# A change to a kernel

A Trainium2 kernel in raw Bass. Each change is traced through the code before it is run; then its result is given, and at the end why.

## The inputs

From the reference program:

~~~python
D_MODEL = 1024
BATCH = 1
SEQ = 512
DEPTH = 2
N_A_LAYERS = DEPTH // 2
N_B_LAYERS = DEPTH - N_A_LAYERS
SSM_EXPAND = 2
D_INNER = SSM_EXPAND * D_MODEL
SSM_HEAD_DIM = 64
SSM_HEADS = D_INNER // SSM_HEAD_DIM
SSM_GROUPS = 4
SSM_STATE = 128
CONV_WIDTH = 4
CHUNK = 256
CONV_DIM = D_INNER + 2 * SSM_GROUPS * SSM_STATE
SSM_IN_DIM = D_INNER + CONV_DIM + SSM_HEADS
MLA_HEADS = 16
QK_NOPE = 64
QK_ROPE = 32
V_HEAD = 64
Q_LORA = 384
KV_LORA = 256
ROPE_BASE = 10000.0
Q_BLOCK = 128
MLA_IN_DIM = Q_LORA + MLA_HEADS * V_HEAD
EPS = 1e-6
DEPTH_2 = 1
GRID_W = 64
CTX_LEN = 256
HEAD_DIM = 128
N_Q_HEADS = 8
N_KV_HEADS = 2
Q_PER_KV = N_Q_HEADS // N_KV_HEADS
ROPE_THETA = 10000.0
GLA_HEADS = 4
GLA_DK = D_MODEL // (2 * GLA_HEADS)
GLA_DV = D_MODEL // GLA_HEADS
GLA_GATE_RANK = 16
GLA_GATE_NORM = 16.0
GLA_CHUNK = 64
D_FF = 4 * D_MODEL
N_CTX_GROUPS = 6
D_IN = int(sum(IN_SIZES))
IN_OFFSETS = tuple(int(o) for o in np.cumsum(IN_SIZES)[:-1])
_drawn_inputs = setup_inputs
def setup_inputs(seed=0):
    out = dict(first_inputs(seed))
    for name, value in second_inputs(seed + 1).items():
        if name != "x":
            out[name + "_2"] = value
    return out
def setup_inputs(seed=0):
    import zlib
    import numpy as np
    out = dict(_drawn_inputs(seed))
    spreads = {}
    factors = {'g_pre': 4.94,
     'ssm_conv_b': 5.26,
     'ssm_g_out': 7.669,
     'kv_g_in': 8.0,
     'kv_g_latent': 8.0,
     'mla_g_q': 8.0,
     'g_final': 5.455,
     'ctx_2': 3.895,
     'c_ctx_2': 3.172,
     'norm1_2': 8.0,
     'q_norm_2': 8.0,
     'k_norm_2': 8.0,
     'w_gk_fwd_2': 5.293,
     'b_gk_fwd_2': 27.152,
     'w_gk_bwd_2': 4.656,
     'b_gk_bwd_2': 24.318,
     'gla_norm_2': 26.761,
     'norm2_2': 17.282,
     'ssm_D': 3.173}
    for name, (base, spread) in spreads.items():
        noise = np.random.default_rng([zlib.crc32(name.encode()), seed]).standard_normal(out[name].shape)
        drawn = base * np.exp(spread * noise) if base else spread * noise
        out[name] = jnp.asarray(drawn.astype(out[name].dtype))
    for name, factor in factors.items():
        out[name] = (out[name] * factor).astype(out[name].dtype)
    return out
~~~

## The kernel

This version passes the check below. Parts that the changes do not touch are left out, as marked.

~~~python
import numpy as np
import concourse.bass as bass
from concourse import mybir
from concourse.alu_op_type import AluOpType as ALU
from contextlib import ExitStack, contextmanager
F32 = mybir.dt.float32
F32R = mybir.dt.float32r
BF16 = mybir.dt.bfloat16
I32 = mybir.dt.int32
U8 = mybir.dt.uint8
ACT = mybir.ActivationFunctionType
AX = mybir.AxisListType
P = 128
T = 512
# ... lines 15 to 30 left out
MH = 16
NOPE, ROPE, VH = 64, 32, 64
QK = NOPE + ROPE
QL, KVL = 384, 256
QLC, KVC = QL // P, KVL // P
QUAD = 4
CTX = 256
TA = T + CTX
HD = 128
KVH, QH, QPK = 2, 8, 4
# ... lines 41 to 43 left out
GLH, DK, DV = 4, 128, 256
# ... lines 45 to 49 left out
GK_COL = AV_COL + KVH * HD
GV_COL = GK_COL + GLH * DK
LR_COL = GV_COL + GLH * DV
AQ_COL = LR_COL + 32
GQ_COL = AQ_COL + QH * HD
GO_COL = GQ_COL + GLH * DK
# ... lines 56 to 69 left out
ADA_W = 4
# ... lines 71 to 156 left out
        self.eng, self.sem, self.n, self.base = eng, sem, 0, 0
# ... lines 158 to 168 left out
def _build(nc, ins, out):
    KB = 1024
    ctx = ExitStack()
    with ctx:
# ... lines 173 to 175 left out
        def at(name, shape, dtype, offset):
            size = int(np.prod(shape[1:])) * mybir.dt.size(dtype)
            assert offset + size <= SLAB, (name, offset + size)
            return nc.alloc_sbuf_tensor_at(name, shape, dtype, offset=base + offset)
# ... lines 180 to 189 left out
        def sem(name):
            if name not in sems:
                sems[name] = ctx.enter_context(nc.semaphore(name))
            return sems[name]
        fixed = Region(0, 155 * KB)
# ... lines 195 to 201 left out
        ch = fixed("ch", [P, DC, CTX], F32R)
        ctx_f = at("ctx_f", [P, DC, CTX], F32, fixed.at - DC * CTX * 4)
# ... lines 204 to 206 left out
        cl = fixed("cl", [P, DC, CTX], F32R)
# ... lines 208 to 212 left out
        norm_ln_at = fixed.at
# ... lines 214 to 226 left out
        gain1 = fixed("gain1", [P, DC, 2])
        gain2 = fixed("gain2", [P, DC])
        gain1_final = fixed("gain1_final", [P, DC])
# ... lines 230 to 239 stand in the diff
        dcol = fixed("dcol", [P, NH // 2])
        ps = ctx.enter_context(nc.psum_tensor("ps", [P, 8, T], F32))
        def bank(n, parts=slice(0, P), cols=slice(0, T)):
            return ps[parts, n, cols]
        HEAD_BANKS = ((2, 3), (4, 5))
        ARENA, ARENA_END = 155 * KB, 208 * KB
        after = Region(ARENA_END, SLAB)
# ... lines 247 to 251 left out
        rot = r("rot", [P, 2, T])
# ... lines 253 to 255 left out
        acc_free = [sem("acc_free0"), sem("acc_free1")]
# ... lines 257 to 275 left out
        ACC0 = {}
# ... lines 277 to 292 left out
        def following(stage, n, ahead=2):
# ... lines 294 to 296 left out
            while n >= per * trips:
                n -= per * trips
                at_ = names.index(stage) + 1
# ... lines 300 to 318 left out
        def unit_source(stage, i, n):
# ... lines 320 to 334 left out
            if stage == "mla_in":
# ... lines 336 to 338 left out
                at_ = k * P + (QL if what == "gate" else 0)
# ... lines 340 to 357 left out
            if stage == "gla":
                kind, h, c = GLA_UNITS[n]
                at_ = {"k": GK_COL + h * DK, "q": GQ_COL + h * DK, "v": GV_COL + h * DV + c * P, "g": GO_COL + h * DV + c * P}[kind]
# ... lines 361 to 398 left out
        CW = W0 + W1
# ... lines 400 to 404 left out
        for name, a in (("bl", b_at + 8 * T * 4), ("cl", cl_at)):
            r2 = Region(a, a + 4 * T * 4)
# ... lines 407 to 411 left out
        r2 = Region(b_at + 4 * T * 4, b_at + 8 * T * 4)
        xdt = r2("xdt", [P, TT, GH * HP])
        r2 = Region(b_at + 12 * T * 4, b_at + 16 * T * 4)
        xw = r2("xw", [P, 2, GH * HP])
        r2 = Region(dt_at, ARENA_END)
        dt_u, dt_e, dt_l, dt_v, dt_a, dt_w, dt_t = (r2(f"dt_{k}", [32, T]) for k in "uelvawt")
# ... lines 418 to 420 left out
        r2 = Region(ARENA_END, rope_at)
        turn, red, red2 = (r2(name, [P, T]) for name in ("turn", "red", "red2"))
        r2 = Region(norm_v_at, norm_v_at + 3 * T * 4)
        part_f, part_b, ones_row = r2("part_f", [32, T]), r2("part_b", [32, T], BF16), r2("ones_row", [32, SSM_CHUNK])
# ... lines 425 to 430 left out
        SEEN = [(t + 1) * P for t in range(TT)]
        SEEN_AT = [sum(SEEN[:t]) for t in range(TT)]
        raw_at = r.at
        probs = r("probs", [P, 2, sum(SEEN)])
        probs_t = [r("probs_t0", [P, TT, T]), at("probs_t1", [P, TT, T], F32, norm_sq_at)]
        keys = [at(f"keys{s}", [P, MH // 2, T], F32, keys_at + s * DC * T * 4) for s in range(2)]
        queries = [at(f"queries{s}", [P, 3, T], F32, b_at + (s * DC + 5) * T * 4) for s in range(2)]
        r2 = Region(raw_at, ARENA_END)
        ckv_raw = r2("ckv_raw", [P, KVC, T])
        cq_raw = r2("cq_raw", [P, QLC, T])
        kr_raw = r2("kr_raw", [ROPE, T])
        kr = r2("kr", [ROPE, T])
        x_rstd = r2("x_rstd", [P, T])
        def load_unit(sp, stage, i, n):
            s, size = slot(stage, n), UNITS[stage][3][n]
            src = unit_source(stage, i, n)
            sp.wait_ge(lo_ready, low_count(stage, i, n, -LOW_PIECES))
            here(sp)
            sp.dma_start(flat(raw, s, size, src.shape[1]), src).then_inc(raw_loaded[s], 16)
        def load_ada(act, m):
# ... lines 451 to 456 left out
            src = ada[:, 2 * pair:2 * pair + 2, block * (ADA_W * P):(block + 1) * (ADA_W * P)]
            act.dma_start(ada_raw[m % 3][:], src).then_inc(ada_loaded[m % 3], 16)
# ... lines 459 to 467 left out
        def by_head(stage, s):
            size, widths = UNITS[stage][3][0], (NOPE, P - NOPE) if stage == "mla_kv" else (NOPE, ROPE)
            n, at_ = size // sum(widths), 0
            source = flat(raw, s, size).rearrange("p (n c) -> p n c", n=n)
            for w in widths:
                part = slice(n * at_, n * (at_ + w))
# ... lines 474 to 477 left out
        def split_low(pool, stage, i, n):
# ... lines 479 to 486 left out
            for at_ in range(0, size, piece):
                part = slice(at_, min(at_ + piece, size))
                nc.gpsimd.tensor_tensor(wl[:, s, part], raw[:, s, part], wh[:, s, part].bitcast(F32),
                                        ALU.subtract).then_inc(lo_ready, LOW_PIECES * (part.stop - part.start) // size)
        def split_high(act, stage, i, n, size=None):
# ... lines 492 to 499 left out
            nc.scalar.activation(flat(wh, s, size), flat(raw, s, size), ACT.Copy).then_inc(hi_ready, 1)
# ... lines 501 to 521 left out
        def accumulate(dst, w_hi, w_lo, x_hi, x_lo, before=None, ks=None, low=None):
# ... lines 523 to 532 left out
        def project(dst, stage, n, x_hi, x_lo, k, m, cols=None, before=None, ks=None, low=None):
            s, cols = slot(stage, n), cols or slice(0, m)
# ... lines 535 to 552 left out
        def norm_pe_summed(pe, name, src, b=NORM_BANK):
            pe.wait_ge(norm_sq_ready, NORM_AT[name][1] + 1)
            nc.tensor.matmul(bank(b), ones[:], src, start=True, stop=True).then_inc(norm_sq_used, 1)
        SQUARED_AT = {"mla": 0, "final": DC, "norm2": 2 * DC}
        SUMMED_AT = {"mla": 0, "final": DC + 1, "norm2": 2 * DC + 3}
        def square_chunk(act, name, src, s, gain=None):
# ... lines 559 to 564 left out
        def sum_chunk(dve, name, c, s, kinds=1):
            dve.wait_ge(sem("chunk_summed"), c + (SUMMED_AT[name] + 1))
            dve.wait_ge(sem("chunk_squared"), c + (SQUARED_AT[name] + 1))
            nc.vector.tensor_tensor(norm_v[:, 1:1 + kinds], norm_v[:, 1:1 + kinds], norm_sq[:, s:s + kinds],
                                    ALU.add).then_inc(sem("chunk_summed"), 1)
# ... lines 570 to 572 left out
        def norm_squares(act, name, src, n=T, after=None, before=None, count=None):
            _, sq, _, c, _ = NORM_AT[name]
            for j in range(sq, sq + (count or c)):
# ... lines 576 to 581 left out
                nc.scalar.activation(norm_sq[:, j % 2, 0:n], src(j - sq), ACT.Square).then_inc(norm_sq_ready, 1)
# ... lines 583 to 591 left out
        def norm_act(act, name, src, width, n=T, after=None, b=NORM_BANK, eps=EPS, dst=rstd[:]):
# ... lines 593 to 604 left out
        def norm_dve(dve, name, src, gain, hi, lo, shift=None, n=T, at_=0, count=None):
# ... lines 606 to 608 left out
            for j in range(c + 1):
# ... lines 610 to 616 left out
                if j:
                    dve.wait_ge(norm_v_ready, w)
                    dve.wait_ge(norm_hi, w)
                    nc.vector.scalar_tensor_tensor(lo(j - 1), norm_v[:, (w - 1) % 3, 0:n],
                                                   0.0 if shift is None else shift(j - 1), hi(j - 1).bitcast(F32),
                                                   ALU.add, ALU.subtract).then_inc(norm_lo, 1)
        def gained_high(act, hi, c, gain):
            nc.scalar.activation(hi[:, c], resid[:, c], ACT.Identity, scale=V(gain + c)).then_inc(norm_hi, 1)
        def gained_low(dve, hi, lo, c, gain, count):
            dve.wait_ge(norm_hi, NORM_AT["mla"][2] + count + 1)
            nc.vector.scalar_tensor_tensor(lo[:, c], resid[:, c], V(gain + c), hi[:, c].bitcast(F32), ALU.mult,
                                           ALU.subtract).then_inc(norm_lo, 1)
        def norm_chunk(eng, name, at_=0):
            return lambda k: eng.wait_ge(norm_lo, NORM_AT[name][2] + at_ + k + 1)
# ... lines 631 to 834 left out
        def act_start(act):
# ... lines 836 to 838 left out
            for c in range(DC):
                act.wait_ge(sem("x_turned"), c + 1)
                nc.scalar.activation(resid[:, c], bank(3 + c % 2), ACT.Copy).then_inc(sem("x_copied"), 1)
# ... lines 842 to 848 left out
        def act_mamba(act):
# ... lines 850 to 855 left out
            def take_conv(stage, i, g, n):
# ... lines 857 to 861 left out
                nc.scalar.activation(conv_in[:, n, PAD:PAD + T], bank(n % 2), ACT.Copy).then_inc(acc_free[n % 2], 1)
                split_ahead(act, stage, i, n)
            def take_ctx(c):
                act.wait_ge(sem("ctx_turned"), c // 2 + 1)
                nc.scalar.activation(ctx_f[:, c:c + 2].rearrange("p c t -> p (c t)"), bank(CTX_BANKS[c // 2]), ACT.Copy).then_inc(sem("ctx_copied"), 1)
# ... lines 867 to 894 left out
            def heads(g):
                for h in range(GH):
# ... lines 897 to 899 left out
                    for j in range(4):
                        k, cols = j // 2, (slice(0, W0), slice(W0, CW))[j % 2]
# ... lines 902 to 921 left out
            def high(g, p):
                act.wait_ge(sem("gv_ready"), g * 4 + p + 1)
                nc.scalar.activation(bh[:, normed_at(g) + p], norm_v[:, p % 3], ACT.Copy).then_inc(sem("ghi_ready"), 1)
# ... lines 925 to 931 left out
            for g in range(GROUPS - 1):
# ... lines 933 to 935 left out
                nc.scalar.activation(zs[:, 0], bank(0), ACT.Copy).then_inc(acc_free[0], 1)
# ... lines 937 to 988 left out
        def dve_start(dve):
# ... lines 990 to 1005 left out
            nc.vector.tensor_tensor(norm_sq[:, 0].rearrange("p (t n) -> p t n", n=P), ident[:].unsqueeze(1).broadcast_to([P, TT, P]),
                                    norm_v[:, 1, 0:TT].unsqueeze(2).broadcast_to([P, TT, P]), ALU.mult).then_inc(norm_sq_ready, 1)
# ... lines 1008 to 1014 left out
        def dve_mamba(dve):
# ... lines 1016 to 1020 left out
            nc.vector.tensor_scalar(dt_u[:], bank(1, slice(0, NH)), ssm_a[:, 0:1], None, ALU.add).then_inc(acc_free[1], 1)
# ... lines 1022 to 1027 left out
            for k in range(2):
                c = slice(k * SSM_CHUNK, (k + 1) * SSM_CHUNK)
                nc.vector.tensor_tensor_scan(cum[:, c], ones_row[:], dt_a[:, c], 0.0, ALU.mult, ALU.add).then_inc(sem("cum_ready"), 1)
# ... lines 1031 to 1091 left out
            def heads_in(g):
                nc.vector.tensor_copy(head_b[:], rows_b[:, g * GH:(g + 1) * GH].unsqueeze(2).broadcast_to([3 * NH, GH, P])).then_inc(sem("heads_in"), 1)
# ... lines 1094 to 1125 left out
            def take_modulation(phase):
# ... lines 1127 to 1130 left out
                nc.vector.tensor_tensor(mod[:, phase * n:(phase + 1) * n], sums, bias, ALU.add).then_inc(sem("mod_taken"), 1)
# ... lines 1132 to 1150 left out
            def heads(g):
                def take(pair):
                    dve.wait_ge(sem("y_ready"), g * 4 + pair + 1 + AHEAD)
                    nc.vector.scalar_tensor_tensor(xs[:, pair], xs[:, pair], dcol[:, g * 4 + pair:g * 4 + pair + 1], bank(6 + pair % 2),
                                                   ALU.mult, ALU.add).then_inc(sem("y_taken"), 1)
# ... lines 1156 to 1172 left out
            def sum_squares(g, parts):
                for p in parts:
# ... lines 1175 to 1177 left out
                    nc.vector.tensor_tensor(norm_sq[:, 0], norm_sq[:, 0], norm_sq[:, 1] if p == 1 else norm_v[:, p - 2],
                                            ALU.add).then_inc(sem("gsq_summed"), 1)
            def normed(g, between=None):
# ... lines 1181 to 1183 left out
                for p in range(5):
# ... lines 1185 to 1192 left out
                    if p:
                        dve.wait_ge(sem("ghi_ready"), g * 4 + p)
                        nc.vector.tensor_tensor(bl[:, normed_at(g) + p - 1], norm_v[:, (p - 1) % 3], bh[:, normed_at(g) + p - 1].bitcast(F32),
                                                ALU.subtract).then_inc(sem("glo_ready"), 1)
                dve.wait_ge(sem("glo_ready"), g * 4 + 4)
            def output(stage, i, n0, w, halves=(0, 1)):
                for c in halves:
                    dve.wait_ge(*((unit_done, unit(stage, i, n0 + w) + 1 + CREDIT) if c else
                                  (sem("half_done"), 4 * (i if stage == "ssm" else GROUPS - 1) + w + 1)))
                    nc.vector.tensor_tensor(resid[:, 2 * w + c], resid[:, 2 * w + c], bank(c), ALU.add).then_inc(acc_free[c], 1)
# ... lines 1203 to 1240 left out
            def last_of_group(c):
                dve.wait_ge(*((unit_done, unit("ssm", GROUPS - 2, 13) + 1 + CREDIT) if c else (sem("half_done"), 4 * (GROUPS - 1))))
                nc.vector.tensor_tensor(resid[:, 6 + c], resid[:, 6 + c], bank(c), ALU.add).then_inc(acc_free[c], 1)
            normed(GROUPS - 1, last_of_group)
            dve.wait_ge(sem("mod_taken"), CTX_BLOCKS // 2)
            for a in range(2):
                st(nc.vector.scalar_tensor_tensor(gain1[:, :, a], mod[:, DC:2 * DC, a], 1.0, V(V_N1, DC), ALU.add, ALU.mult))
# ... lines 1248 to 1257 left out
            done(dve, 2, 1 + ACC0["mla_in"][1], acc_free[1])
        MLA_SCALE = QK ** -0.5
        HALVES = list(range(16, 32)) + list(range(16))
# ... lines 1261 to 1266 stand in the diff
                pe.wait_ge(acc_free[n % 2], ACC0["mla_in"][n % 2] + n // 2 + 1)
                x, m = ((bh, bl) if what in ("kv", "rope") else (ah, al)), (ROPE if what == "rope" else P)
                project(bank(n % 2, slice(0, m)), "mla_in", n, chunk(x[0]), chunk(x[1]), DC, m,
# ... lines 1270 to 1272 left out
                elif n == 2:
                    pe.wait_ge(norm_rstd, 2 * NORM_AT["ctx"][0] - 1)
                    pe.wait_ge(norm_sq_ready, NORM_AT["ctx"][1] + DC + 1)
                    nc.tensor.matmul(bank(NORM_BANK)[:, 0:CTX], ones[:], norm_v[:, 2, 0:CTX], start=True, stop=True).then_inc(norm_sq_used, 1)
                elif n == 9:
                    norm_pe(pe, "cq")
                elif n == 10:
                    norm_pe(pe, "ckv")
            def project_kv(u):
                s, m = slot("mla_kv", u), KVC * QUAD * NOPE
# ... lines 1283 to 1303 left out
            def project_q(u, piece):
                s, m = slot("mla_q", u), QLC * QUAD * NOPE
                part, cols = (slice(m, m + QLC * P), slice(0, P)) if piece == 0 else (slice(0, m), slice((piece - 1) * P, piece * P))
# ... lines 1307 to 1311 left out
                accumulate(bank(b), [vh[:, k, cols] for k in range(QLC)], [vl[:, k, cols] for k in range(QLC)],
# ... lines 1313 to 1315 left out
            def scores(h):
                u, j = divmod(h, QUAD)
                pe.wait_ge(sem("k_roped"), 2 * u + 2)
                pe.wait_ge(sem("k_taken"), h + 1)
                pe.wait_ge(sem("q_taken"), h + 1)
# ... lines 1321 to 1330 stand in the diff
            def turn_probs(h, part):
                tiles = TURNS[part]
                pe.wait_ge(sem("probs_ready"), h * TT + tiles[-1] + 1)
                if part < 2 and h == 0:
                    pe.wait_ge(sem("v_taken"), 2 * QUADS - 1 + part)
                elif part == 2:
# ... lines 1337 to 1381 left out
        SCORE_AT = ((2, 0), (2, P), (3, 0), (4, 0))
        TURNS = ((0, 1), (2,), (3,))
        def act_mla(act):
# ... lines 1385 to 1416 left out
            def take_k(u):
                for pr in range(2):
                    act.wait_ge(sem("k_projected"), 2 * u + pr + 1)
                    nc.scalar.activation(keys[0][0:NOPE, 2 * u + pr], bank(pr, slice(0, NOPE)), ACT.Copy).then_inc(sem("k_taken"), 1)
                    nc.scalar.activation(keys[1][0:NOPE, 2 * u + pr], bank(pr, slice(NOPE, P)), ACT.Copy).then_inc(sem("k_taken"), 1)
                    act.wait_ge(sem("k_taken"), 4 * u + 2 * pr + 2)
                    act.sem_inc(acc_free[pr], 1)
            def take_q(u, piece):
                act.wait_ge(*((sem("q_projected"), 2 * u + piece + 1) if piece < 2 else (unit_done, unit("mla_q", 0, u) + 1 + CREDIT)))
                if piece == 0:
                    if u:
                        act.wait_ge(sem("q_roped"), QUAD * u)
                    nc.scalar.activation(q_rot[:], bank(0), ACT.Copy, scale=MLA_SCALE).then_inc(acc_free[0], 1)
# ... lines 1430 to 1433 left out
                nc.scalar.activation(query(h, slice(0, NOPE)), bank(b, slice(0, NOPE)), ACT.Copy, scale=MLA_SCALE).then_inc(sem("q_taken"), 1)
                nc.scalar.activation(query(h + 1, slice(0, NOPE)), bank(b, slice(NOPE, P)), ACT.Copy, scale=MLA_SCALE).then_inc(sem("q_taken"), 1)
# ... lines 1436 to 1439 left out
            def exp(h, t):
                b, at_ = SCORE_AT[t]
# ... lines 1442 to 1456 left out
            def gate_high(pair):
                act.wait_ge(sem("o_taken"), pair + 1)
                nc.scalar.activation(ah[:, pair], norm_v[:, 0], ACT.Copy).then_inc(sem("o_high"), 1)
# ... lines 1460 to 1499 left out
        def dve_mla(dve):
# ... lines 1501 to 1503 left out
            def take_in(n):
# ... lines 1505 to 1508 left out
                R = slice(0, ROPE if what == "rope" else P)
                dst = kr_raw[:] if what == "rope" else {"q": cq_raw, "kv": ckv_raw, "gate": gates}[what][:, k]
                nc.vector.tensor_tensor(dst, bank(n % 2, R), x_rstd[R], ALU.mult).then_inc(acc_free[n % 2], 1)
            st = dve_steps[0]
            sin, cos = rope_cs[:, 1], rope_cs[:, 0]
            def sum_ctx():
                first, acc = NORM_AT["ctx"][1], norm_v[:, 2, 0:CTX]
                for j in range(first, first + DC):
                    dve.wait_ge(norm_sq_ready, j + 1)
                    if j > first:
                        dve.wait_ge(norm_sq_used, j)
                        nc.vector.tensor_tensor(acc, acc, norm_sq[:, j % 2, 0:CTX], ALU.add).then_inc(norm_sq_used, 1)
                    else:
                        nc.vector.tensor_copy(acc, norm_sq[:, j % 2, 0:CTX]).then_inc(norm_sq_used, 1)
                dve.wait_ge(norm_sq_used, first + DC)
                dve.sem_inc(norm_sq_ready, 1)
            def turn_pairs(src, R):
                st(nc.vector.stream_shuffle(rot[R, 1], src, HALVES))
                st(nc.vector.tensor_tensor(rot[R, 0], src, cos[R], ALU.mult))
                st.wait()
                st(nc.vector.tensor_tensor(rot[R, 1], rot[R, 1], sin[R], ALU.mult))
                st.wait()
            def norm_ctx(half):
                norm_dve(dve, "ctx", chunk(ctx_f, half * (DC // 2)), lambda j: gain1[:, half * (DC // 2) + j, 1:2],
                         chunk(ch, half * (DC // 2)), chunk(cl, half * (DC // 2)), lambda j: mod[:, half * (DC // 2) + j, 1:2], CTX,
                         at_=half * (DC // 2), count=DC // 2)
# ... lines 1535 to 1540 left out
            norm_ctx(1)
            for n in range(5, 9):
                take_in(n)
            R = slice(0, ROPE)
            dve.wait_ge(acc_free[0], ACC0["mla_in"][0] + 6)
            turn_pairs(kr_raw[:], R)
            st(nc.vector.tensor_tensor(kr[:], rot[R, 0], rot[R, 1], ALU.add))
            take_in(9)
            norm_dve(dve, "cq", chunk(cq_raw), lambda j: V(V_GQ + j), chunk(bh, KVC), chunk(bl, KVC))
            take_in(10)
            norm_dve(dve, "ckv", chunk(ckv_raw), lambda j: V(V_GLAT + j), chunk(bh), chunk(bl))
            for n in range(11, 14):
                take_in(n)
            def spread_k(u):
                for s in range(2):
                    nc.vector.tensor_copy(keys[s][ROPE_AT, 2 * u:2 * u + 2], kr[:].rearrange("p (a n) -> p a n", a=1).broadcast_to([ROPE, 2, T])
                                          ).then_inc(sem("k_roped"), 1)
            def take_v(u):
                for two in range(2):
                    dve.wait_ge(*((sem("v_projected"), u + 1) if two == 0 else (unit_done, unit("mla_kv", 0, u) + 1 + CREDIT)))
                    nc.vector.tensor_copy(vals[:, 2 * two:2 * two + 2, u * QUAD * VH:(u + 1) * QUAD * VH],
                                          bank(6 + two).rearrange("p (t d) -> p t d", t=2)).then_inc(sem("v_taken"), 1)
# ... lines 1563 to 1567 left out
            def rope_q(u, j):
                h, R = QUAD * u + j, slice(j * ROPE, (j + 1) * ROPE)
                if h >= RING:
                    dve.wait_ge(sem("scores_ready"), 3 * (h + 1 - RING))
                nc.vector.tensor_tensor(query(h, ROPE_AT), rot[R, 0], rot[R, 1], ALU.add).then_inc(sem("q_roped"), 1)
            def top(h, t):
                b, at_ = SCORE_AT[t]
                dve.wait_ge(sem("scores_ready"), h * 3 + max(t, 1))
                nc.vector.tensor_reduce(nmax[:, h % 2, t:t + 1], bank(b)[:, at_:at_ + SEEN[t]], AX.X, ALU.max,
                                        negate=True).then_inc(sem("max_ready"), 1)
            def scale(h, t):
# ... lines 1579 to 1581 left out
                pr = probs[:, h % 2, SEEN_AT[t]:SEEN_AT[t] + SEEN[t]]
# ... lines 1583 to 1596 left out
            def gate_low(pair):
                dve.wait_ge(sem("o_taken"), pair + 1)
                dve.wait_ge(sem("o_high"), pair + 1)
                nc.vector.tensor_tensor(al[:, pair], norm_v[:, 0], ah[:, pair].bitcast(F32), ALU.subtract).then_inc(sem("o_low"), 1)
# ... lines 1601 to 1606 stand in the diff
            softmax(0)
            rope_q(0, 2)
            rope_q(0, 3)
            for h in range(MH):
# ... lines 1611 to 1617 left out
                if u < QUADS:
                    if j == 0:
                        turn_q(u)
                    elif j < 3:
# ... lines 1622 to 1627 left out
            with trips(dve, UNITS["mla_out"][2]) as i:
                for n in range(2):
                    dve.wait_ge(unit_done, unit("mla_out", i, n) + 1 + CREDIT)
                    o = resid[:, bass.ds(i * 2 + n, 1)].rearrange("p a n -> p (a n)")
                    nc.vector.tensor_tensor(o, o, bank(n), ALU.add).then_inc(acc_free[n], 1)
                    sum_chunk(dve, "final", i * 2 + n, 0, 2)
            done(dve, 3, 1 + ACC0["lr"][1], acc_free[1])
# ... lines 1635 to 1639 left out
        def dve_between(dve):
            dve.wait_ge(sem("chunk_summed"), SUMMED_AT["final"] + DC + 1)
            nc.vector.scalar_tensor_tensor(norm_v[:, 2], norm_v[:, 1], EPS, norm_v[:, 2], ALU.mult, ALU.add).then_inc(sem("chunk_summed"), 1)
# ... lines 1643 to 1645 left out
            norm_dve(dve, "norm1", chunk(resid), lambda j: gain1_final[:, j:j + 1], chunk(ah), chunk(al), lambda j: mod[:, j, 0:1])
        def gained(dve, c):
            if c == 0:
# ... lines 1649 to 1656 stand in the diff
        v_tok = r("v_tok", [P, KT, KVH * HD])
        p_sq = r("p_sq", [P, TA])
        p_rstd = r("p_rstd", [P, TA])
# ... lines 1660 to 1663 left out
        g_probs = r("g_probs", [P, 2, TA])
# ... lines 1665 to 1671 left out
        k_sq = [at(f"k_sq{n}", [P, TA], F32, a) for n, a in enumerate((probs_t_at, probs_at))]
        k_rstd = [at(f"k_rstd{n}", [P, TA], F32, a + TA * 4) for n, a in enumerate((probs_t_at, probs_at))]
# ... lines 1674 to 1683 left out
        QK_ALL = T + TA
# ... lines 1685 to 1699 left out
        before, before_c, total, total_e = [], [], [], []
# ... lines 1701 to 1712 left out
        def pe_gqa(pe):
# ... lines 1714 to 1716 left out
            def project_k(n):
# ... lines 1718 to 1724 left out
                project_ctx("gqa", K_UNIT + n, bank(side)[:, 0:CTX], P).then_inc(unit_done, 1)
            def sum_k(n):
# ... lines 1727 to 1729 left out
                nc.tensor.matmul(bank(7)[:, 0:CTX], ones[:], k_sq[n][:, T:TA], start=True, stop=True).then_inc(sem("k_sums"), 1)
# ... lines 1731 to 1758 left out
            def scores(n):
# ... lines 1760 to 1771 left out
                nc.tensor.matmul(bank(b + 1)[:, 0:CTX], q, k_feat[:, j // QPK, T:TA], start=True, stop=True).then_inc(sem("g_scores"), 1)
# ... lines 1773 to 1787 left out
            pe.wait_ge(acc_free[1], ACC0["lr"][1] + 1)
            project_ctx("lr", 0, bank(1, slice(0, 32), slice(0, CTX)), 32).then_inc(sem("lr_ctx"), 1)
# ... lines 1790 to 1792 left out
            pe.wait_ge(acc_free[0], ACC0["lr"][0] + 1)
# ... lines 1794 to 1823 left out
        def act_gqa(act):
            def take_k(n):
# ... lines 1826 to 1829 left out
                nc.scalar.activation(k_sq[n][:, T:TA], bank(side)[:, 0:CTX], ACT.Square).then_inc(sem("k_squared"), 1)
# ... lines 1831 to 1833 left out
            def scale_k(n):
                act.wait_ge(sem("k_sums"), n + 1)
                nc.scalar.activation(k_rstd[n][:], ps[:, 6:8].rearrange("p b n -> p (b n)")[:, 0:TA], ACT.Ln, bias=EPS,
# ... lines 1837 to 1851 left out
            def exp(n):
# ... lines 1853 to 1856 left out
                nc.scalar.activation(g_probs[:, n % 2], ps[:, b:b + 2].rearrange("p b n -> p (b n)")[:, 0:TA], ACT.Exp,
                                     bias=g_nmax[:, n % 2:n % 2 + 1], accum_out=g_rsum[:, n % 2:n % 2 + 1]).then_inc(sem("g_exp"), 1)
            def copy_turned(n):
                act.wait_ge(sem("g_turned"), n + 1)
                if n >= 2:
                    act.wait_ge(sem("g_o"), n - 1)
                nc.scalar.activation(g_probs_t[:, n % 2].rearrange("p k n -> p (k n)"), ps[:, 6:8].rearrange("p b n -> p (b n)")[:, 0:TA],
                                     ACT.Copy).then_inc(sem("g_copied"), 1)
# ... lines 1865 to 1888 stand in the diff
                split_ahead(act, "gqa", 0, half)
            take_q(0)
            split_ahead(act, "gqa", 0, q_unit(0))
# ... lines 1892 to 1897 left out
            for n in range(NQ):
# ... lines 1899 to 1901 left out
                if t == 1 and j + 1 < QH:
                    scale_q(j + 1)
                if n + 1 < NQ:
                    exp(n + 1)
                if t == 0 and j + 1 < QH:
                    take_q(j + 1)
# ... lines 1908 to 1915 stand in the diff
            st = dve_steps[0]
            def turn(src, kind, dst, release):
                st(nc.vector.stream_shuffle(p_sin[:], src, HALVES))
                nc.vector.tensor_tensor(dst, src, head_cs[:, kind, 0], ALU.mult).then_inc(release, 1)
            def turned(kind, dst, *released):
# ... lines 1921 to 1924 left out
                st(nc.vector.tensor_tensor(dst, dst, p_sin[:], ALU.add))
# ... lines 1926 to 1932 left out
            def scale_k(n):
# ... lines 1934 to 1937 left out
                nc.vector.tensor_tensor(k_feat[:, n, T:TA], k_feat[:, n, T:TA], k_rstd[n][:, T:TA], ALU.mult).then_inc(sem("k_ready"), 1)
# ... lines 1939 to 1957 left out
            def top(n):
                b = score_bank(n)
                dve.wait_ge(sem("g_scores"), n + 1)
                nc.vector.tensor_reduce(g_nmax[:, n % 2:n % 2 + 1], ps[:, b:b + 2].rearrange("p b n -> p (b n)")[:, 0:TA],
# ... lines 1962 to 1965 left out
                st.wait()
                nc.vector.tensor_scalar(g_probs[:, n % 2], g_probs[:, n % 2], g_rinv[:, n % 2:n % 2 + 1], None,
                                        ALU.mult).then_inc(sem("g_probs_ready"), 1)
# ... lines 1969 to 1983 stand in the diff
            turned_q(0)
            scale_q(0)
# ... lines 1986 to 1991 left out
            for n in range(NQ):
# ... lines 1993 to 1997 left out
                if t == 2 and j + 1 < QH:
# ... lines 1999 to 2001 left out
                if t == 0 and j + 1 < QH:
                    turn_q(j + 1)
                if t == 1 and j + 1 < QH:
                    turned_q(j + 1)
# ... lines 2006 to 2013 stand in the diff
            done(dve, 4, ACC0["branch_a"][1] + 1, acc_free[1])
        LATE_DONE = [sum(LATE_STEPS[:i]) // 2 for i in range(DC)]
        def pe_branch(pe, name):
# ... lines 2017 to 2024 left out
            for i in range(DC):
                for n in range(2):
# ... lines 2027 to 2029 left out
                    if name == "branch_g" and i == 0 and n == 0:
                        project(bank(0), name, 0, chunk(ah), chunk(al), DC, P, ks=range(0, DC // 2))
                        gla_squares_sum(pe, GLH - 1)
# ... lines 2033 to 2043 left out
        def act_branch(act, name):
            taken = sem(name + "_taken")
            late = 0
            def merged_high(c):
                nc.scalar.activation(merged_hi[:, c], merged[:, c], ACT.Copy).then_inc(sem("merged_high"), 1)
# ... lines 2049 to 2069 left out
        def dve_branch(dve, name, first):
# ... lines 2071 to 2073 left out
            def merged_low(c):
                dve.wait_ge(sem("merged_high"), c + 1)
                nc.vector.tensor_tensor(merged_lo[:, c], merged[:, c], merged_hi[:, c].bitcast(F32), ALU.subtract).then_inc(sem("merged_low"), 1)
# ... lines 2077 to 2096 left out
            for i in range(DC):
# ... lines 2098 to 2111 left out
                else:
                    nc.vector.tensor_tensor(merged[:, i], merged[:, i], branch_prod[:], ALU.add).then_inc(taken, 1)
# ... lines 2114 to 2117 left out
            if first:
                dve.wait_ge(sem("mod_summed"), CTX_BLOCKS + LATE_BLOCKS)
                c, n = CTX_BLOCKS * ADA_W, LATE_BLOCKS * ADA_W
                st(nc.vector.tensor_tensor(mod[:, c:c + n, 0], bank(2)[:, 0:n], V(V_BADA + c, n), ALU.add))
                st.wait()
                st(nc.vector.scalar_tensor_tensor(gain2[:], mod[:, 4 * DC:5 * DC, 0], 1.0, V(V_N2, DC), ALU.add, ALU.mult))
# ... lines 2124 to 2131 left out
        gla_sq = lambda h: pairs[0] if h == GLH - 1 else gated
# ... lines 2133 to 2138 left out
        def pe_gla(pe):
            lows = {}
            def piece(job, part):
# ... lines 2142 to 2151 stand in the diff
                    gla_free(pe, job, 1)
                    project(bank(1)[:, 0:CTX], "gla", n, chunk(ch), chunk(cl), DC, P).then_inc(unit_done, 1)
                    return
# ... lines 2155 to 2161 left out
            def head(h):
# ... lines 2163 to 2211 left out
                for l in range(NL):
# ... lines 2213 to 2216 left out
                    elif h:
# ... lines 2218 to 2224 left out
                    elif l == 2:
# ... lines 2226 to 2234 left out
                pe.wait_ge(sem("level_taken"), (h + 1) * HEAD_LEVELS)
                for t in range(TT):
                    tile = slice(t * P, (t + 1) * P)
# ... lines 2238 to 2245 stand in the diff
                head(h)
        def act_gla(act):
            st = Steps(act, sem("gla_act_steps"))
            mains = [job for job in GLA_UNITS if job[0] in "kv"]
            def evacuate(job, part):
                kind, h, c = job
                if kind == "d":
                    act.wait_ge(sem("decay_in"), h * 2 + c + 1)
# ... lines 2254 to 2257 left out
                    nc.scalar.activation(gate_u[c][:, T:TA], bank(1)[:, 0:CTX], ACT.Identity, bias=bias).then_inc(acc_free[1], 1)
                    return
                n, s = GLA_UNITS.index(job), h % 2
                if kind in "kv":
                    dst, off = (qk[s], T) if kind == "k" else (v_feat[c], 0)
                    if part == 1:
                        act.wait_ge(sem("gla_main"), mains.index(job) + 1)
                        nc.scalar.activation(dst[:, off:off + T], bank(0), ACT.Copy).then_inc(acc_free[0], 1)
                    elif part == 2:
                        act.wait_ge(unit_done, unit("gla", 0, n) + 1 + CREDIT)
                        nc.scalar.activation(dst[:, off + T:off + TA], bank(1)[:, 0:CTX], ACT.Copy).then_inc(acc_free[1], 1)
                        split_ahead(act, "gla", 0, n)
                elif part == 1:
                    act.wait_ge(unit_done, unit("gla", 0, n) + 1 + CREDIT)
                    if kind == "q":
                        nc.scalar.activation(qk[s][:, 0:T], bank(0), ACT.Copy, scale=DK ** -0.5).then_inc(acc_free[0], 1)
                    else:
                        if 0 < h < GLH - 1:
                            act.wait_ge(sem("gla_y"), 2 * h)
                        nc.scalar.activation(gos[h // 3][:, c], bank(c), ACT.Copy).then_inc(acc_free[c], 1)
# ... lines 2278 to 2312 left out
            def copy_k_hat(h, d):
# ... lines 2314 to 2317 left out
                nc.scalar.activation(k_hat_t[d][:, TT:KT].rearrange("p k n -> p (k n)"), bank(6)[:, 0:CTX], ACT.Copy).then_inc(sem("k_hat_copied"), 1)
# ... lines 2319 to 2386 left out
        def dve_gla(dve):
# ... lines 2388 to 2391 left out
            def gate_sums(h, d, part):
                s, u = h % 2, gate_u[d]
                scan = lambda t: nc.vector.tensor_tensor_scan(before[s][:, d, t, 1:P + 1], ones[:], u[:, t * P:(t + 1) * P], 0.0, ALU.mult, ALU.add)
                if part == 0:
                    dve.wait_ge(sem("decay_l"), h * 2 + d + 1)
                    nc.vector.scalar_tensor_tensor(u[:], u[:], 0.0, gate_l[:], ALU.min, ALU.subtract).then_inc(sem("decay_l_used"), 1)
# ... lines 2398 to 2405 left out
                nc.vector.tensor_tensor_scan(before_c[s][:, d, P + 1:], ones[:], u[:, T + P:TA], before_c[s][:, d, P:P + 1],
                                             ALU.mult, ALU.add).then_inc(sem("sums_in"), 1)
                dve.wait_ge(sem("sums_in"), h * 2 + d + 1)
                nc.vector.tensor_scalar(total[s][:, d, 0:TT], before[s][:, d, :, P], 1.0 / GATE_NORM, None, ALU.mult)
                nc.vector.tensor_scalar(total[s][:, d, TT:], before_c[s][:, d, CTX:], 1.0 / GATE_NORM, None, ALU.mult).then_inc(sem("totals"), 1)
# ... lines 2411 to 2435 left out
            def state(h, d, n):
# ... lines 2437 to 2442 left out
                else:
                    dve.wait_ge(sem("gla_state"), k - 1)
                    last = ORDER[d][n - 1]
                    nc.vector.scalar_tensor_tensor(s_state[:, d, n % 2], s_state[:, d, (n - 1) % 2], total_e[h % 2][:, d, last:last + 1],
                                                   bank(6 + d)[:, 0:DV], ALU.mult, ALU.add).then_inc(sem("gla_state"), 1)
# ... lines 2448 to 2465 left out
            def low(h, cs):
# ... lines 2467 to 2469 left out
                nc.vector.tensor_tensor(bl[:, part], gated[:, cs[0]:cs[-1] + 1], bh[:, part].bitcast(F32), ALU.subtract).then_inc(sem("gla_low"), len(cs))
            def head(h):
# ... lines 2472 to 2481 left out
                nc.vector.scalar_tensor_tensor(mix[:], bank(4).rearrange("p (t n) -> p t n", n=P), 2.0,
                                               ident[:].unsqueeze(1).broadcast_to([P, TT, P]), ALU.mult, ALU.mult).then_inc(sem("level_taken"), 1)
# ... lines 2484 to 2515 left out
            dve.wait_ge(sem("gla_low"), 2 * GLH)
# ... lines 2517 to 2567 left out
        def act_end(act):
# ... lines 2569 to 2576 left out
            def block(i):
                for n in range(DC + 1):
# ... lines 2579 to 2583 left out
                    if n:
                        act.wait_ge(sem("hid_ready"), i * DC + n + AHEAD)
                        nc.scalar.activation(bh[:, n - 1], norm_v[:, (n - 1) % 2], ACT.Copy).then_inc(sem("hid_high"), 1)
# ... lines 2587 to 2590 left out
        def dve_end(dve):
            st = dve_steps[0]
            sums_clear(dve, "norm2")
            with trips(dve, UNITS["out"][2]) as i:
# ... lines 2595 to 2598 left out
                for n in range(2):
                    dve.wait_ge(unit_done, i * 2 + (unit("out", 0, n) + 1 + CREDIT))
                    o = col(resid, i * 2 + n)
                    nc.vector.scalar_tensor_tensor(o, bank(n), gate_pair[:, n:n + 1], o, ALU.mult, ALU.add).then_inc(acc_free[n], 1)
# ... lines 2603 to 2609 left out
            def block(i):
                for n in range(DC + 1):
# ... lines 2612 to 2620 left out
                    if n:
                        dve.wait_ge(sem("hid_high"), i * DC + n)
                        nc.vector.tensor_tensor(bl[:, n - 1], norm_v[:, (n - 1) % 2], bh[:, n - 1].bitcast(F32), ALU.subtract).then_inc(sem("hid_low"), 1)
                for c in range(DC):
                    dve.wait_ge(unit_done, i * 16 + (unit("mlp", 0, DC + c) + 1 + CREDIT))
                    nc.vector.scalar_tensor_tensor(resid[:, c], bank(c % 2), mod[:, 5 * DC + c, 0:1], resid[:, c], ALU.mult,
                                                   ALU.add).then_inc(acc_free[c % 2], 1)
# ... lines 2628 to 2639 left out
        def _(sp):
# ... lines 2641 to 2649 left out
            sp.dma_start(pos_i[:], ins["positions"].broadcast_to([P, T])).then_inc(sem("angle_in"), 16)
# ... lines 2651 to 2656 left out
            sp.dma_start(d_all[:], ins["ssm_D"].broadcast_to([P, NH])).then_inc(consts_in, 16)
            sp.wait_ge(sem("dve_steps"), 1)
            sp.dma_start(wgk[0:16, 0, :], ins["w_gk_fwd_2"][0]).then_inc(consts_in, 16)
# ... lines 2660 to 2767 left out
~~~

## The check

Each version is built for the chip and then run in the instruction-level simulator with its race detector on. The run must end, and the outputs must be finite and agree with the reference within bounds. A version can fail by a data race, a semaphore race, a deadlock, NaN or inf, wrong values, a read of memory that it has not written, or a refusal by the build. The simulator fills memory that was never written with NaN and refuses most reads of bytes that still belong to an earlier tile. The race detector takes semaphore waits and drains, with what follows from them, as order. Queue order serves between TensorE's matmuls and transposes, except in the row-tile case below; on another engine it does not order a compute instruction's write after an earlier compute instruction's read, whatever the distance. It also counts as data races, when nothing orders them, two engines on one PSUM bank and 32-partition quadrant, reads included; two matmuls from different row tiles of one tiling mode into one bank and quadrant; and two Pool instructions in which different Q7 cores both read or both write the same 16 partitions, the cores being counted from each operand's start partition. A wait on an engine's compute instruction covers its earlier compute instructions. Most reads of SBUF or PSUM bytes last written under another tensor's name are refused, padding included.

## Change 1, to the kernel above

~~~diff
--- before.py
+++ after.py
@@ -230,10 +230,7 @@
         gos_at = fixed.at
         axcos = fixed("axcos", [P, T])
         axsin = fixed("axsin", [P, T])
-        wgs_at = fixed.at
-        wgs = fixed("wgs", [P, 2, GLH * DK], F32R)
-        wgk = at("wgk", [32, 2, GLH * DK], F32, wgs_at)
-        wg_hi = at("wg_hi", [32, 2, GLH * DK], F32R, norm_ln_at)
+        wgk = fixed("wgk", [32, 2, GLH * DK])
         ROPE_AT = slice(NOPE, QK)
         small = fixed("small", [P, 2])
         ssm_a = fixed("ssm_a", [32, 4])
@@ -1261,6 +1258,7 @@
         QUADS = MH // QUAD
         RING = 6
         query = lambda h, parts: queries[h % RING // 3][parts, h % 3]
+        PAST = slice(QK, P)
         def pe_mla(pe):
             for n, (what, _) in enumerate(MLA_IN):
                 low = unit_high(pe, "mla_in", 0, n)
@@ -1321,10 +1319,12 @@
                 pe.wait_ge(sem("q_roped"), h + 1)
                 if h:
                     pe.wait_ge(sem("exp_done"), h * TT)
+                else:
+                    pe.wait_ge(sem("padded"), 2)
                 for t in range(TT):
                     b, at_ = SCORE_AT[t]
-                    nc.tensor.matmul(bank(b)[:, at_:at_ + SEEN[t]], query(h, slice(0, QK))[:, t * P:(t + 1) * P],
-                                     keys[h % 2][0:QK, h // 2, 0:SEEN[t]], start=True, stop=False)
+                    nc.tensor.matmul(bank(b)[:, at_:at_ + SEEN[t]], query(h, slice(0, P))[:, t * P:(t + 1) * P],
+                                     keys[h % 2][:, h // 2, 0:SEEN[t]], start=True, stop=False)
                     ins_ = nc.tensor.matmul(bank(b)[:, at_ + t * P:at_ + SEEN[t]], ident_b[:], earlier_b[:], start=False, stop=True)
                     if t:
                         ins_.then_inc(sem("scores_ready"), 1)
@@ -1601,6 +1601,9 @@
             for u in range(QUADS):
                 spread_k(u)
                 take_v(u)
+                if u == 0:
+                    for s in range(2):
+                        nc.vector.memset(queries[s][PAST], 0.0).then_inc(sem("padded"), 1)
             turn_q(0)
             rope_q(0, 0)
             rope_q(0, 1)
@@ -1649,8 +1652,7 @@
                 dve.wait_ge(norm_rstd, 2 * NORM_AT["final"][0] + 2)
             nc.vector.scalar_tensor_tensor(resid[:, c], resid[:, c], V(V_GFIN + c), norm_sq[:, 1], ALU.mult, ALU.mult).then_inc(sem("x2_ready"), 1)
         r = Region(ARENA, ARENA_END)
-        lr_s = r("lr_s", [P, TA], F32R)
-        QUARTER = [slice(32 * k, 32 * (k + 1)) for k in range(4)]
+        lr_f = r("lr_f", [32, TA])
         second_at = r.at
         KT = TA // P
         k_feat = r("k_feat", [P, KVH, TA])
@@ -1865,24 +1867,10 @@
             def high(j):
                 act.wait_ge(sem("g_o"), TT * (j + 1))
                 nc.scalar.activation(bh[:, j], bank(1), ACT.Copy).then_inc(sem("g_high"), 1)
-            def stack_high(j):
-                if j == 0:
-                    nc.scalar.activation(wg_hi[:], wgk[:], ACT.Copy).then_inc(sem("decay_high"), 1)
-                elif j == 1:
-                    nc.scalar.activation(lr_s[QUARTER[1]], lr_s[QUARTER[0]].bitcast(F32), ACT.Copy).then_inc(sem("decay_high"), 1)
-                elif j == 2:
-                    for b in range(2):
-                        act.wait_ge(acc_free[b], ACC0["lr"][b] + 2)
-                    nc.scalar.activation(lr_s[QUARTER[3]], lr_s[QUARTER[2]].bitcast(F32), ACT.Copy).then_inc(sem("decay_high"), 1)
-                elif j == 3:
-                    nc.scalar.activation(wgs[QUARTER[2]], wg_hi[:].bitcast(F32), ACT.Copy).then_inc(sem("decay_high"), 1)
-                elif j == 6:
-                    act.wait_ge(sem("decay_low"), 2)
-                    nc.scalar.activation(wgs[QUARTER[0]], wg_hi[:].bitcast(F32), ACT.Copy).then_inc(sem("decay_high"), 1)
             act.wait_ge(sem("lr_ctx"), 1)
-            nc.scalar.activation(lr_s[QUARTER[0], T:TA], bank(1, slice(0, 32), slice(0, CTX)), ACT.Copy).then_inc(sem("decay_high"), 1)
+            nc.scalar.activation(lr_f[:, T:TA], bank(1, slice(0, 32), slice(0, CTX)), ACT.Copy).then_inc(acc_free[1], 1)
             act.wait_ge(unit_done, unit("lr", 0, 0) + 1 + CREDIT)
-            nc.scalar.activation(lr_s[QUARTER[0], 0:T], bank(0, slice(0, 32)), ACT.Copy).then_inc(sem("decay_high"), 1)
+            nc.scalar.activation(lr_f[:, 0:T], bank(0, slice(0, 32)), ACT.Copy).then_inc(acc_free[0], 1)
             split_ahead(act, "lr", 0, 0)
             for half in range(2):
                 act.wait_ge(unit_done, unit("gqa", 0, half) + 1 + CREDIT)
@@ -1908,8 +1896,6 @@
                 copy_turned(n)
                 if t == 2 and j + 1 < QH:
                     split_ahead(act, "gqa", 0, q_unit(j + 1))
-                if t == 3:
-                    stack_high(j)
             high(QH - 1)
             done(act, 4)
         def dve_gqa(dve):
@@ -1969,15 +1955,7 @@
             def low(j):
                 dve.wait_ge(sem("g_high"), j + 1)
                 nc.vector.tensor_tensor(bl[:, j], bank(1), bh[:, j].bitcast(F32), ALU.subtract).then_inc(acc_free[1], 1)
-            def lr_low(k, b, cols, src):
-                dve.wait_ge(sem("decay_high"), k + 1)
-                nc.vector.tensor_tensor(lr_s[QUARTER[2], cols], src, lr_s[QUARTER[0], cols].bitcast(F32), ALU.subtract).then_inc(acc_free[b], 1)
-            def stack_low(k):
-                dve.wait_ge(sem("decay_high"), 3)
-                nc.vector.tensor_tensor(wgs[QUARTER[(1, 3)[k]]], wgk[:], wg_hi[:].bitcast(F32), ALU.subtract).then_inc(sem("decay_low"), 1)
             dve.wait_ge(sem("head_tables"), 2)
-            lr_low(0, 1, slice(T, TA), bank(1, slice(0, 32), slice(0, CTX)))
-            lr_low(1, 0, slice(0, T), bank(0, slice(0, 32)))
             for part in range(3):
                 take_v(part)
             turn_q(0)
@@ -2006,8 +1984,6 @@
                 if t == 3 and j < QH // 2:
                     gained(dve, 2 * j)
                     gained(dve, 2 * j + 1)
-                elif t == 3 and j < QH // 2 + 2:
-                    stack_low(j - QH // 2)
             low(QH - 1)
             dve.wait_ge(sem("x2_ready"), DC)
             dve.wait_ge(acc_free[0], ACC0["branch_a"][0] + 1)
@@ -2142,10 +2118,10 @@
                 kind, h, c = job
                 if kind == "d":
                     gla_free(pe, job, 0)
-                    w = wgs[:, c, h * DK:(h + 1) * DK]
-                    nc.tensor.matmul(bank(0), w, lr_s[:, 0:T], start=True, stop=True)
+                    w = wgk[:, c, h * DK:(h + 1) * DK]
+                    nc.tensor.matmul(bank(0), w, lr_f[:, 0:T], start=True, stop=True)
                     gla_free(pe, job, 1)
-                    nc.tensor.matmul(bank(1)[:, 0:CTX], w, lr_s[:, T:TA], start=True, stop=True).then_inc(sem("decay_in"), 1)
+                    nc.tensor.matmul(bank(1)[:, 0:CTX], w, lr_f[:, T:TA], start=True, stop=True).then_inc(sem("decay_in"), 1)
                     return
                 n = GLA_UNITS.index(job)
                 if part == 2:
@@ -2238,8 +2214,6 @@
                     for c in range(2):
                         ins_ = nc.tensor.matmul(bank(2 + c)[:, tile], vt[:, t, c * P:(c + 1) * P], mix[:, t], start=False, stop=t == TT - 1)
                 ins_.then_inc(sem("gla_o"), 1)
-            pe.wait_ge(sem("decay_high"), 7)
-            pe.wait_ge(sem("decay_low"), 2)
             for job, part in GLA_ENTRY:
                 piece(job, part)
             for h in range(GLH):
~~~

### Trace

1. The hunks, in order.
- H1: drops `wgs` [128,2,512] F32R, the alias `wgk` and `wg_hi`; `wgk` becomes its own `fixed` [32,2,512] F32.
- H2: adds `PAST = slice(96, 128)`.
- H3: `scores` waits `padded` >= 2 at h = 0; the score matmul contracts over partitions 0:128 of `queries` and `keys` instead of 0:96; banks 2, 3, 4.
- H4: `dve_mla` memsets `queries[s][96:128]` for s = 0, 1 at u = 0, each `padded` += 1.
- H5: `lr_s` [128,768] F32R becomes `lr_f` [32,768] F32; `QUARTER` goes.
- H6: `stack_high` goes; the two ScalarE copies from banks 1 and 0 write `lr_f` and increment `acc_free[1]`, `acc_free[0]`.
- H7: the `stack_high` call goes.
- H8: `lr_low`, `stack_low` and the two `lr_low` calls go.
- H9: the `stack_low` call goes.
- H10: decay matmuls read `wgk` and `lr_f`, K = 32, banks 0 and 1.
- H11: TensorE waits on `decay_high` >= 7 and `decay_low` >= 2 go.

2. Layout, H1 and H5. `wgs` took 2·512·4 = 4096 bytes per partition; `wgk` takes 2·512·4 = 4096. `lr_s` and `lr_f` both take 768·4 = 3072. No later offset moves, and the DMA into `wgk[0:16, 0, :]` lands at the same address under the same name.

3. The new score operands, H3. With h = 0, t = 0: `SCORE_AT[0] = (2, 0)`, `SEEN[0] = 128`. lhsT is `queries[0][0:128, 0][:, 0:128]`, rhs is `keys[0][:, 0, 0:128]`, output `bank(2)[:, 0:128]`. Both are F32 in SBUF from partition 0, K = 128, and the largest N is `SEEN[3] = 512`, one bank. The shapes agree and fit the array. The new bytes read are partitions 96:128 of both tensors.

4. Who writes `queries[.][96:128]`? The memset covers `queries[s][PAST]`, shape [32,3,512], for both s, so all six ring slots (`h % RING // 3`, `h % 3`). `padded` goes 1, 2 and has no other incrementer; `pe.wait_ge(sem("padded"), 2)` precedes the first score matmul, and later heads follow on the TensorE queue. The other writers, `take_q` (0:64) and `rope_q` (64:96), touch other partitions. The query side is written and ordered before its first read.

5. Does the memset overwrite bytes still in use? `queries[s]` lies at `b_at + (s*DC + 5)*T*4`. With DC = 8 (1024/128) that is chunks 5 to 7 and 13 to 15 from `b_at`. If `bh` and `bl` start at chunks 0 and 8, these are `bh[:,5:8]` and `bl[:,5:8]`. TensorE read those in the `mla_in` projections of "kv" and "rope", which use DC chunks of `(bh, bl)`. VectorE has run `take_in(11..13)` before the memset, and `take_v(0)` immediately before it waits `v_projected` >= 1 and then `unit_done` for `mla_kv` unit 0. Those TensorE instructions come after all `mla_in` matmuls, and a wait covers earlier instructions of that engine, so TensorE's reads are ordered. The normed `ckv` and `cq` occupy chunks 0:2 and 2:5 (`chunk(bh, KVC)`, QLC = 3), below chunk 5. VectorE's own earlier accesses to chunks 5 to 7 in `gained_low`, which reads `hi[:, c]`, signal `norm_lo`. The `before=` argument that would make TensorE wait on it is in left-out lines (1270 to 1272), so that link is not settled by the printed code.

6. Who writes `keys[.][96:128]`? The printed writers under the names `keys0`, `keys1` are:
- `take_k`: `keys[0][0:NOPE, 2*u+pr]` and `keys[1][0:NOPE, 2*u+pr]`, partitions 0:64.
- `spread_k`: `keys[s][ROPE_AT, 2*u:2*u+2]`, partitions 64:96.
For u = 0..3 these fill all 8 head slots, partitions 0:96 only. The passing code read `[0:QK]` only, and the diff adds no write to `keys`: the loop of H4 names `queries` alone. `keys[s]` is placed by `at(..., keys_at + s*DC*T*4)`, an alias at a given offset; the line defining `keys_at` is left out. The stride of DC·T·4 = 16384 bytes equals the tensor's own size, 8·512·4. Two cases remain for partitions 96:128: the bytes were last written under another tensor's name, or never written. The check refuses the first as a foreign read, padding included, and the second is a read of unwritten memory. Zero queries do not rescue it: the refusal is on the read itself, and an unwritten row holds NaN, where 0·NaN is NaN. The first such read is h = 0, t = 0, `keys[0][96:128, 0, 0:128]`, reached on every schedule once `k_roped` >= 2, `k_taken` >= 1, `q_taken` >= 1, `q_roped` >= 1 and `padded` >= 2 hold.

7. Can the run reach that matmul? `padded` reaches 2 after `spread_k(0)` and `take_v(0)`, which depend on the `mla_kv` projections, issued by TensorE ahead of `scores(0)` as the waits on `k_taken` require. No cycle arises from the new wait, so the read of step 6 executes.

8. `acc_free` counts, H6 and H8. Before: `lr_low(0, 1, ...)` gave `acc_free[1]` += 1 and `lr_low(1, 0, ...)` gave `acc_free[0]` += 1. After: the two ScalarE copies give the same single increments, each on the instruction that reads the bank, after `lr_ctx` >= 1 and `unit_done`. Totals are unchanged, so waits built on `ACC0` see the same values. Banks 0 and 1 now have one reader each.

9. Waits that leave with the removed blocks: `acc_free[b] >= ACC0["lr"][b] + 2` and `decay_low` >= 2 on ScalarE; `decay_high` >= 1, 2, 3 on VectorE; `decay_high` >= 7 and `decay_low` >= 2 on TensorE. They guarded `lr_s`, `wgs` with its old alias `wgk`, and `wg_hi`, all gone, and also VectorE's reads of banks 1 and 0 in `lr_low`, gone too. Is `lr_f` still ordered before the decay matmul? TensorE cannot reuse banks 0 and 1 for the GQA units without `acc_free` passing the increments of step 8, which sit on the `lr_f` writes, and `pe_gla` follows on the same queue. One loss is possible: VectorE no longer waits on ScalarE before `take_v`; that function's own waits are left out.

10. Decay matmul, H10. For c = 0, h = 0: lhsT `wgk[0:32, 0, 0:128]`, rhs `lr_f[0:32, 0:512]`, output `bank(0)` [128,512]; then `lr_f[:, 512:768]` into `bank(1)[:, 0:256]`. Both operands are F32 from partition 0, K = 32, row tile 0, and the two outputs are different banks. `lr_f` is written whole, columns 0:512 and 512:768. The old ScalarE copy read all of `wgk[:]`, so its 32 partitions have writers under that name. TensorE's order after `consts_in` depends on left-out lines. The decay matmuls all lie after MLA.

11. Weighing. The build should accept the operands of steps 3 and 10, and the layout is unchanged. The possible races of steps 5 and 9 rest on left-out lines; only step 5 precedes the scores, and the waits in `take_v(0)` cover its main part. The read of `keys[0][96:128]` in step 6 has no writer under that name and occurs on every schedule, in the first score matmul of MLA. The run is expected to stop there on a read of unwritten or foreign bytes.

Verdict before the run: it reads memory that it has not written, or goes out of bounds (chance of passing: 4 in 100).

### Result

The version read memory that it had not written, or went out of bounds.

~~~text
RuntimeError: Attempt to read data for sbuf tensor keys0_141 (id: 99) accessed memory that's potentially conflicting with
  - ah_50 (line 179, 
~~~

## Trying a fix

Step 6 found this fault: `keys0_141` (id 99) is `keys[0]`, and its unwritten partitions 96:128 still belong to `ah_50`, whose own entry carries line 179 before the message is cut. A repair must write `keys[s][PAST]` for both `s` before `scores(0)`.

~~~diff
--- before.py
+++ after.py
@@ -1321,5 +1321,5 @@
                     pe.wait_ge(sem("exp_done"), h * TT)
                 else:
-                    pe.wait_ge(sem("padded"), 2)
+                    pe.wait_ge(sem("padded"), 4)
                 for t in range(TT):
                     b, at_ = SCORE_AT[t]
@@ -1605,4 +1605,5 @@
                     for s in range(2):
                         nc.vector.memset(queries[s][PAST], 0.0).then_inc(sem("padded"), 1)
+                        nc.vector.memset(keys[s][PAST], 0.0).then_inc(sem("padded"), 1)
             turn_q(0)
             rope_q(0, 0)
~~~

Both score operands then hold zeros in partitions 96:128 under their own names, and `padded` reaches exactly 4 before the first score matmul. `take_v(0)` has already waited for a TensorE unit after every `mla_in` matmul, so the old reads of `ah` and `al` should be ordered before the new writes. No space is added. What remains is a likely small risk: a left-out tensor living in those rows, or a missing order for `wgk` or `lr_f`. Chance of passing: 80 in 100.

The patched version passed the check.

The run confirms that zeroing both operands lets the widened score read pass; it was not run on a chip, and no hunk was tested alone. The patch cures the fault and keeps the whole change; it adds two VectorE memsets that `scores(0)` waits for. The forecast's "old reads of `ah` and `al`" guesses at left-out lines what lies under `keys[1]`, and its claim about `take_v(0)` rests on a call order that is left out. Its "must" is too strict: `scores(0)` reads only `keys[0]`, so `keys[1][PAST]` need only be written before `scores(1)`, and going back to the `0:QK` slices would also end the read.

## Why change 1 failed

The deciding rule is the check's: most reads of bytes last written under another tensor's name are refused, this matmul's included, even where the other operand of the matmul is zero there. The read is likely the matmul at h = 0, t = 0; the message names no instruction. In the earlier passing kernel the `0:QK` slice kept the read off those partitions.

On a chip, not run, likely only the checker objects: `ah` holds finite activations that `mla_in` multiplies, and they meet zeroed query rows. What lies under `keys1` is not printed; a NaN or inf there would spoil the scores.

The trace in hindsight. Step 6 decided it, and it holds. It left two cases open because `keys_at` is left out; the message settles on foreign bytes, those of `ah`.

Step 5 guessed where `bh` and `bl` start and lacked the `before=` lines. Step 7 gives a ground that the printed code does not bear: `spread_k` holds no wait, and `k_taken` >= 1 does not by itself cover the V projections that `take_v(0)` awaits. Its conclusion holds, because `scores(0)` already waits for `q_roped` >= 1, which VectorE gives only after every `take_v`. Steps 9 and 10 rested on left-out lines for bank reuse, the waits of `take_v`, the writers of `wgk` and the order after `consts_in`. The patched version keeps the `queries` memset and the decay matmuls and does not bring the removed waits back, so the checker finds no fault in those places; that settles nothing about the chip.

To carry over. When a matmul's contraction is widened to more partitions, list the writers of the added partitions for both operands, each under its own tensor name. Zeroing one side does not make the read of an aliased, unwritten other side acceptable to the check.
